# A change to a kernel

A Trainium2 kernel in Tile. Each change is traced through the code before it is run; then its result is given, and at the end why.

## The inputs

From the reference program:

~~~python
D_MODEL = 2048
BATCH = 1
SEQ = 256
DEPTH = 2
CTX_LEN = 256
GRID_W = 64
Q_BLOCK = 128
ROPE_THETA = 10000.0
EPS = 1e-6
GQA_HEADS = 8
GQA_KV_HEADS = 2
GQA_GROUP = GQA_HEADS // GQA_KV_HEADS
GQA_HEAD_DIM = 128
GQA_WIDTH = GQA_HEADS * GQA_HEAD_DIM
MLA_HEADS = 8
MLA_NOPE_DIM = 128
MLA_ROPE_DIM = 64
MLA_QK_DIM = MLA_NOPE_DIM + MLA_ROPE_DIM
MLA_V_DIM = 128
MLA_Q_RANK = 512
MLA_KV_RANK = 512
MLA_WIDTH = MLA_HEADS * MLA_V_DIM
D_MIX = GQA_WIDTH + MLA_WIDTH
IN_SIZES = (GQA_WIDTH, GQA_KV_HEADS * GQA_HEAD_DIM, GQA_KV_HEADS * GQA_HEAD_DIM, GQA_WIDTH,
            MLA_Q_RANK, MLA_KV_RANK, MLA_ROPE_DIM, MLA_WIDTH)
D_IN = GQA_WIDTH + 2 * GQA_KV_HEADS * GQA_HEAD_DIM + GQA_WIDTH + MLA_Q_RANK + MLA_KV_RANK + MLA_ROPE_DIM + MLA_WIDTH
DEPTH_2 = 1
CHUNK = 64
Q_BLOCK_2 = 2 * CHUNK
MIX_WIDTH = D_MODEL
ATTN_WIDTH = MIX_WIDTH // 2
ATTN_HEADS = 8
ATTN_HEAD_DIM = ATTN_WIDTH // ATTN_HEADS
LRU_WIDTH = MIX_WIDTH - ATTN_WIDTH
LRU_BLOCKS = 8
CONV_WIDTH = 4
def setup_inputs(seed=0):
    out = dict(first_inputs(seed))
    for name, value in second_inputs(seed + 1).items():
        if name != "x":
            out[name + "_2"] = value
    return out
def setup_inputs(seed=0):
    import zlib
    import numpy as np
    out = dict(_drawn_inputs(seed))
    spreads = {}
    factors = {'b_ada': 5.084,
     'norm_g': 8.0,
     'q_gain': 8.0,
     'k_gain': 8.0,
     'cq_gain': 8.0,
     'ckv_gain': 8.0,
     'conv_b_2': 3.819,
     'lru_b_a_2': 38.438,
     'lru_b_x_2': 8.0,
     'g_attn_out_2': 2.913,
     'g_lru_out_2': 3.094}
    for name, (base, spread) in spreads.items():
        noise = np.random.default_rng([zlib.crc32(name.encode()), seed]).standard_normal(out[name].shape)
        drawn = base * np.exp(spread * noise) if base else spread * noise
        out[name] = __import__('jax').numpy.asarray(drawn.astype(out[name].dtype))
    for name, factor in factors.items():
        out[name] = (out[name] * factor).astype(out[name].dtype)
    return out
~~~

## The kernel

This version passes the check below. Parts that the changes do not touch are left out, as marked.

~~~python
from contextlib import ExitStack
import concourse.bass as bass
import concourse.tile as tile
from concourse import mybir
from concourse._compat import with_exitstack
F32 = mybir.dt.float32
F32R = mybir.dt.float32r
U32 = mybir.dt.uint32
AF = mybir.ActivationFunctionType
OP = mybir.AluOpType
AX = mybir.AxisListType
PSUM = bass.MemoryType.PSUM
DRAM = bass.MemoryType.DRAM
D = 2048
NK = 16
EPS = 1e-6
NSLAB = 10
@with_exitstack
def body(ctx: ExitStack, tc: tile.TileContext, A, out, taps):
    nc = tc.nc
    V, S, G, T, Q = nc.vector, nc.scalar, nc.gpsimd, nc.tensor, nc.sync
    const = ctx.enter_context(tc.tile_pool(name="const", bufs=1))
    dram = ctx.enter_context(tc.tile_pool(name="dram", bufs=1, space=DRAM))
    small = ctx.enter_context(tc.tile_pool(name="small", bufs=4))
    keepp = ctx.enter_context(tc.tile_pool(name="keepp", bufs=4))
    left, right = ExitStack(), ExitStack()
    c1 = left.enter_context(tc.tile_pool(name="c1", bufs=1))
    wp = left.enter_context(tc.tile_pool(name="wp", bufs=1))
    tmp = left.enter_context(tc.tile_pool(name="tmp", bufs=3))
    slabp = right.enter_context(tc.tile_pool(name="slabp", bufs=NSLAB, side="right"))
    pp = ctx.enter_context(tc.tile_pool(name="pp", bufs=1, space=PSUM))
    def slab(name, dt=F32):
        return slabp.tile([128, 2048], dt, tag="slab", name=name)
    def keep(name, dt=F32):
        return keepp.tile([128, 2048], dt, tag="keep", name=name)
    def view(ap, a, **kw):
        return ap.rearrange(a, **kw)
    def t512(name="t512"):
        return tmp.tile([128, 512], F32, tag="t512", name=name, bufs=7)
    def bank(tag, name):
        return pp.tile([128, 512], F32, tag=tag, name=name, bufs={"g": 4, "m": 3, "a": 1}[tag])
    def tap(name, ap):
        if taps is not None and name in taps:
            Q.dma_start(taps[name], ap)
    def mm(o, l, r, start, stop):
        T.matmul(out=o, lhsT=l, rhs=r, start=start, stop=stop)
    ident = const.tile([128, 128], F32, name="ident")
    Q.dma_start(ident, A["k_ident"])
    ones = c1.tile([128, 128], F32, name="ones")
    V.memset(ones, 1.0)
    trile = c1.tile([128, 128], F32, name="trile")
    Q.dma_start(trile, A["k_trile"])
    trigt = c1.tile([128, 256], F32, name="trigt")
    V.memset(trigt, 1.0)
    Q.dma_start(trigt[:, 128:256], A["k_trigt"])
    cmask = c1.tile([128, 128], F32, name="cmask")
    Q.dma_start(cmask, A["k_cmask"])
    iota16 = c1.tile([128, 16], F32, name="iota16")
    Q.dma_start(iota16, A["k_iota16"])
    ropeA = c1.tile([128, 2, 2, 128], F32, name="ropeA")
    Q.dma_start(ropeA, A["k_ropeA"])
    ropeB = c1.tile([128, 2, 2, 64], F32, name="ropeB")
    Q.dma_start(ropeB, A["k_ropeB"])
    perm = c1.tile([128, 128], F32, name="perm")
    Q.dma_start(perm, A["k_perm"])
    ropeT = c1.tile([128, 2, 256], F32, name="ropeT")
    Q.dma_start(ropeT, A["k_ropeT"])
    mhalf = const.tile([128, 16], F32, name="mhalf")
    V.memset(mhalf, -0.5)
    def bcast(ap_row, n):
        return bass.AP(tensor=ap_row.tensor, offset=ap_row.offset, ap=[[0, 128], [1, n]])
    def rows16(ap_row, n=16):
        return ap_row.rearrange("(k p) -> k p", p=128)
    def rstd_of(ssq, n, k):
        V.tensor_scalar(ssq, ssq, 1.0 / n, EPS, OP.mult, OP.add)
        G.tensor_tensor(ssq, ssq, mhalf[:, 0:k], OP.pow)
    def split_w(w, eng=None):
        hi = wp.tile(list(w.shape), F32R, tag="wh", name="wh", bufs=2)
        lo = wp.tile(list(w.shape), F32R, tag="wl", name="wl", bufs=2)
        S.copy(hi, w)
        (eng or V).tensor_tensor(lo, w, hi.bitcast(F32), OP.subtract)
        return hi, lo
    def load_w(src):
        w = wp.tile(list(src.shape), F32, tag="wf", name="wf", bufs=3)
        Q.dma_start(w, src)
        return w
    cst = c1.tile([128, NK, 32], F32, name="cst")
    V.memset(cst, 0.0)
    crow = c1.tile([48, 128], F32, name="crow")
    Q.dma_start(crow[0:16], A["c"].rearrange("o (k p) -> (o k) p", p=128))
    Q.dma_start(crow[16:32], A["c_ctx"].rearrange("(k p) -> k p", p=128))
    Q.dma_start(crow[32:48], A["c_2"].rearrange("o (k p) -> (o k) p", p=128))
    S.activation(crow, crow, AF.Silu)
    pc = bank("m", "pc")
    T.transpose(pc[:, 0:48], crow, ident[0:48, 0:48])
    V.tensor_copy(cst[:, :, 0], pc[:, 0:16])
    V.tensor_copy(cst[:, :, 1], pc[:, 16:32])
    V.tensor_copy(cst[:, :, 2], pc[:, 32:48])
    mod = [dram.tile([2, 6144], F32, name=f"mod{l}") for l in range(2)] + [dram.tile([1, 12288], F32, name="mod2")]
    def ada_group(l, g):
        for _ in ada_steps(l, g):
            pass
    def ada_steps(l, g):
        wsrc, bsrc = (A["w_ada"][l], A["b_ada"][l]) if l < 2 else (A["w_ada_2"][0], A["b_ada_2"][0])
        c0 = g * 2048
        bt = t512("adab")
        Q.dma_start(bt, bass.AP(tensor=bsrc.tensor, offset=bsrc.offset + c0, ap=[[512, 4], [0, 32], [1, 512]]))
        pa = bank("a", "pa")
        for k in range(NK):
            w = load_w(wsrc[k * 128:(k + 1) * 128, c0:c0 + 2048])
            for j in range(4):
                mm(pa[32 * j:32 * j + 32, :], cst[:, k, :], w[:, j * 512:(j + 1) * 512], k == 0, k == NK - 1)
            if k < NK - 1:
                yield
        ms = t512("adam")
        V.tensor_tensor(ms, pa, bt, OP.add)
        for i, m in enumerate((0, 1) if l < 2 else (2,)):
            S.dma_start(mod[l][i, c0:c0 + 2048].rearrange("(j c) -> j c", c=512),
                        view(ms, "(j m) c -> m j c", m=32)[m])
        yield
    def background():
        for l, gs in ((0, (2,)), (1, (0, 1, 2)), (2, (0, 1, 2, 4, 3, 5))):
            for g in gs:
                yield from ada_steps(l, g)
    bg = background()
    bg_n = [0]
    def tick(n=1):
        for _ in range(n):
            if next(bg, 1) is None:
                bg_n[0] += 1
    def need(n):
        tick(n - bg_n[0])
    def transposed_split(xn, tbs, hi, lo, scale_bias):
        n = len(tbs)
        for kt in range(NK):
# ... lines 136 to 139 left out
            if scale_bias is None:
                S.copy(h, pt[:, 0:n * 128])
                V.tensor_tensor(lw, pt[:, 0:n * 128], h.bitcast(F32), OP.subtract)
            else:
                t = t512("ht")
                for a, b, sc, bi in scale_bias(kt):
                    S.activation(t[:, a:b], pt[:, a:b], AF.Identity, bias=bi, scale=sc)
                V.tensor_copy(h, t[:, 0:n * 128])
                V.tensor_tensor(lw, t[:, 0:n * 128], h.bitcast(F32), OP.subtract)
    class HT:
        def __init__(self, Tn, name):
            self.T = Tn
            self.per = 2048 // Tn
            n = NK // self.per
            self.h = [slab(f"{name}h{i}", F32R) for i in range(n)]
            self.l = [slab(f"{name}l{i}", F32R) for i in range(n)]
        def _v(self, s, kt, a, b):
            o = (kt % self.per) * self.T
            return s[kt // self.per][:, o + a:o + b]
        def hi(self, kt, a=0, b=None):
            return self._v(self.h, kt, a, self.T if b is None else b)
        def lo(self, kt, a=0, b=None):
            return self._v(self.l, kt, a, self.T if b is None else b)
    def mm3(o, ah, al, bh, bl, start, stop):
        mm(o, ah, bh, start, False)
        mm(o, ah, bl, False, False)
        mm(o, al, bh, False, stop)
# ... lines 167 to 179 left out
        for tb in tbs:
            evac(tb, ps[tb][:, 0:n])
    def gemm_tr(w2d, c0, ht, a, b, evac, n=512, nkt=NK, eng=None):
        ps = [bank("g", "pg") for _ in range(n // 128)]
        for kp in range(nkt // 4):
            w = load_w(w2d[kp * 512:(kp + 1) * 512, c0:c0 + n].rearrange("(k p) c -> p k c", p=128))
            tick()
            for k2 in range(2):
                wh, wl = split_w(w[:, 2 * k2:2 * k2 + 2, :], eng)
                for m in range(n // 128):
                    for k in range(2):
                        kt = kp * 4 + k2 * 2 + k
                        sl = slice(m * 128, (m + 1) * 128)
                        mm3(ps[m][:, 0:b - a], wh[:, k, sl], wl[:, k, sl], ht.hi(kt, a, b), ht.lo(kt, a, b),
                            kt == 0, kt == nkt - 1)
        for m in range(n // 128):
            evac(m, ps[m][:, 0:b - a])
    def softmax_rows(ps, n, scale):
        mx = small.tile([128, 2], F32, tag="mx", name="mx")
        V.reduce_max(mx[:, 0:1], ps[:, 0:n], axis=AX.X)
        V.tensor_scalar(mx[:, 0:1], mx[:, 0:1], -scale, None, OP.mult)
        p = t512("P")
        S.activation(p[:, 0:n], ps[:, 0:n], AF.Exp, bias=mx[:, 0:1], scale=scale, accum_out=mx[:, 1:2])
        V.reciprocal(mx[:, 1:2], mx[:, 1:2])
        V.tensor_scalar(p[:, 0:n], p[:, 0:n], mx[:, 1:2], None, OP.mult)
        return p
    def pt_blocks(p, nb, dst):
        pt = bank("m", "ppt")
        for i in range(nb):
            T.transpose(pt[:, i * 128:(i + 1) * 128], p[:, i * 128:(i + 1) * 128], ident)
        S.copy(dst, view(pt[:, 0:nb * 128], "s (b q) -> s b q", q=128))
    ga_row = {}
    xd = dram.tile([512, 2048], F32, name="xd")
    sgd = [dram.tile([128, NK, 512], F32, name=f"sgd{l}") for l in range(2)]
    gains = c1.tile([128, 2, 2, 128], F32, name="gains")
    for l in range(2):
        Q.dma_start(gains[:, l, 0], bcast(A["q_gain"][l], 128))
        Q.dma_start(gains[:, l, 1], bcast(A["k_gain"][l], 128))
    def load_mods(rows, name):
        r = tmp.tile([128, 128], F32, tag="modr", name="modr", bufs=2)
        for i, a in enumerate(rows):
            Q.dma_start(r[i * 16:(i + 1) * 16], a.rearrange("(k p) -> k p", p=128))
        n = 16 * len(rows)
        pt = bank("m", "pmod")
        T.transpose(pt[:, 0:n], r[0:n], ident[0:n, 0:n])
        m = c1.tile([128, len(rows), 16], F32, name=name)
        V.tensor_copy(m, pt[:, 0:n].rearrange("p (a b) -> p a b", b=16))
        return m
    def x_stats(x):
        q = small.tile([128, 1], F32, tag="ssq", name="ssq", bufs=8)
        j = slab("junk")
        S.activation(j, x, AF.Square, accum_out=q)
        return q
    xt = {}
    ssq = {}
    for tb in (2, 3, 0, 1):
        xt[tb] = keep(f"x{tb}")
        src = A["ctx"][0, tb * 128:(tb + 1) * 128] if tb < 2 else A["x"][0, (tb - 2) * 128:(tb - 1) * 128]
        S.dma_start(xt[tb], src)
        ssq[tb] = x_stats(xt[tb])
    for g in range(2):
        ada_group(0, g)
    for l in range(2):
        qtbs = (0, 1, 2, 3) if l == 0 else (2, 3)
        q0 = 0 if l == 0 else 256
        nq = 512 - q0
        w_in = A["w_in"][l]
# ... lines 247 to 253 left out
        for tb in range(4):
            rstd_of(ssq[tb], D, 1)
            if l == 0:
                pass
            else:
                Q.dma_start(xd[tb * 128:(tb + 1) * 128, :], xt[tb])
            xn[tb] = xt[tb]
            V.tensor_scalar(xn[tb], xt[tb], ssq[tb], None, OP.mult)
        transposed_split(xn, range(4), ht.hi, ht.lo,
                         lambda kt: [(0, 256, m[:, 3, kt:kt + 1], m[:, 2, kt:kt + 1]),
                                     (256, 512, m[:, 1, kt:kt + 1], m[:, 0, kt:kt + 1])])
        def ev_g(h0):
            def f(mi, ps):
                t = t512("sg")
                S.activation(t[:, 0:nq], ps, AF.Silu)
                S.dma_start(sgd[l][:, h0 + mi, 0:nq], t[:, 0:nq])
            return f
# ... lines 271 to 275 left out
        krn = tmp.tile([128, 4, 64], F32, tag="krn", name="krn", bufs=1)
        def ev_nat(tb, ps, c0, n):
            o = (tb % 2) * 1024
            k = min(n, 1024 - c0)
            S.copy(nats[tb // 2][:, o + c0:o + c0 + k], ps[:, 0:k])
            if k < n:
                V.tensor_copy(krn[:, tb], ps[:, k:n])
        if l == 0:
            parts = [(0, 364, qtbs), (364, 362, qtbs), (726, 362, qtbs)]
        else:
            parts = [(0, 512, qtbs), (512, 288, (0, 1, 2, 3)), (800, 288, (0, 1, 2, 3))]
        for c0, n, tbs in parts:
            gemm_nat(w_in, 2560 + c0, n, ht, tbs, lambda tb, ps, c0=c0, n=n: ev_nat(tb, ps, c0, n))
        cqT = [keep(f"cqT{i}", F32R) for i in range(2)]
        ckT = [keep(f"ckT{i}", F32R) for i in range(2)]
        cg = [tmp.tile([128, 512], F32, tag="cg", name=f"cg{l}{i}", bufs=2) for i in range(2)]
        Q.dma_start(cg[0], bcast(A["cq_gain"][l], 512))
        Q.dma_start(cg[1], bcast(A["ckv_gain"][l], 512))
        krT = tmp.tile([128, 512], F32, tag="krT", name=f"krT{l}", bufs=1)
        def cview(t, tb):
            return t.rearrange("p (r t) -> p r t", r=4)[:, :, tb * 128:(tb + 1) * 128]
        for tb in range(4):
            for i, dst in ((0, cqT), (1, ckT)):
                if i == 0 and tb not in qtbs:
                    continue
                o = (tb % 2) * 1024 + i * 512
                x = nats[tb // 2][:, o:o + 512]
                sq = small.tile([128, 1], F32, tag="ssq", name="ssq", bufs=8)
                j = t512("junk")
                S.activation(j, x, AF.Square, accum_out=sq)
                rstd_of(sq, 512, 1)
# ... lines 307 to 312 left out
                V.tensor_tensor(cview(dst[1], tb), pv, cview(dst[0], tb).bitcast(F32), OP.subtract)
            kr = t512("kr")
            if tb < 2:
                V.tensor_copy(kr[:, 0:64], krn[:, tb])
            else:
                x = krn[:, tb]
                cc, ss = ropeB[:, tb - 2, 0], ropeB[:, tb - 2, 1]
# ... lines 320 to 331 left out
        def head_norm_rope(ps, nh, gain, tb):
            n = nh * 128
            sq = t512("hsq")
            S.activation(sq[:, 0:n], ps, AF.Square)
            r = small.tile([128, 4], F32, tag="hr", name="hr", bufs=4)
            V.tensor_reduce(r[:, 0:nh], sq[:, 0:n].rearrange("p (h d) -> p h d", d=128), axis=AX.X, op=OP.add)
            rstd_of(r[:, 0:nh], 128, nh)
            x = t512("hx")
            for h in range(nh):
                s = slice(h * 128, (h + 1) * 128)
# ... lines 342 to 347 left out
            def bc(a):
                return a.unsqueeze(1).to_broadcast([128, nh, a.shape[-1]])
# ... lines 350 to 354 left out
        def ev_kv(tb, ps):
            S.copy(vv[:, tb], ps[:, 256:512])
            x = head_norm_rope(ps[:, 0:256], 2, gains[:, l, 1], tb)
            pt = bank("m", "pkt")
            for h in range(2):
                T.transpose(pt[:, h * 128:(h + 1) * 128], x[:, h * 128:(h + 1) * 128], ident)
            S.copy(kT[:, :, tb * 128:(tb + 1) * 128], pt[:, 0:256].rearrange("p (h t) -> p h t", h=2))
        gemm_nat(w_in, 1024, 512, ht, range(4), ev_kv)
        def ev_q(i):
            def f(tb, ps):
                x = head_norm_rope(ps, 4, gains[:, l, 0], tb)
                pt = bank("m", "pqt")
                for h in range(4):
                    T.transpose(pt[:, h * 128:(h + 1) * 128], x[:, h * 128:(h + 1) * 128], ident)
                S.copy(qT[i].rearrange("p (h t) -> p h t", h=4)[:, :, tb * 128:(tb + 1) * 128],
                       pt.rearrange("p (h t) -> p h t", h=4))
            return f
# ... lines 372 to 374 left out
        def emit_y(ps, h, nh, a, n):
            sg = t512("sgl")
            sgv = sg[:, 0:nh * n].rearrange("p (h t) -> p h t", h=nh)
            Q.dma_start(sgv, sgd[l][:, h:h + nh, a - q0:a - q0 + n])
            y = t512("y")
            V.tensor_tensor(y[:, 0:nh * n], ps[:, 0:nh * n], sg[:, 0:nh * n], OP.mult)
            yv = y[:, 0:nh * n].rearrange("p (h t) -> p h t", h=nh)
            dh = yt.h[h // 4].rearrange("p (k t) -> p k t", k=4)[:, h % 4:h % 4 + nh, a:a + n]
            dl = yt.l[h // 4].rearrange("p (k t) -> p k t", k=4)[:, h % 4:h % 4 + nh, a:a + n]
            S.copy(dh, yv)
            V.tensor_tensor(dl, yv, dh.bitcast(F32), OP.subtract)
        for kvh in range(2):
            for qb in qtbs:
                nb = 2 if qb < 2 else 4
                for h2 in range(2):
                    pts = tmp.tile([128, 4, 256], F32, tag="mpt", name="pts", bufs=2)
# ... lines 391 to 401 left out
        def split_uq(w):
            hi = wp.tile([128, 2, 384], F32R, tag="wh", name="wh", bufs=2)
            lo = wp.tile([128, 2, 384], F32R, tag="wl", name="wl", bufs=2)
            wv = w.rearrange("p k (h c) -> p k h c", c=192)
            for a, b, c0, c1 in ((0, 256, 0, 128), (256, 384, 128, 192)):
                hv, lv = [t[:, :, a:b].rearrange("p k (h c) -> p k h c", h=2) for t in (hi, lo)]
                S.copy(hv, wv[:, :, :, c0:c1])
                V.tensor_tensor(lv, wv[:, :, :, c0:c1], hv.bitcast(F32), OP.subtract)
            return hi, lo
        def cs(t, r, a, b):
            return t[:, r * 512 + a:r * 512 + b]
        for hp in range(4):
# ... lines 414 to 429 left out
            mm(pt[:, 0:256], perm, x, True, True)
            t = t512("rt")
            V.tensor_tensor(t[:, 0:256], pt[:, 0:256], ropeT[:, 1], OP.mult)
            V.tensor_tensor(t[:, 256:512], x, ropeT[:, 0], OP.mult)
# ... lines 434 to 452 left out
            for i in range(2):
                h = hp * 2 + i
                rb = slice(64 * i, 64 * i + 64)
                for qp in sorted({qb // 2 for qb in qtbs}):
                    nb = 2 if qp == 0 else 4
                    pts = tmp.tile([128, 4, 256], F32, tag="mpt", name="mpt", bufs=2)
                    for j in range(2):
# ... lines 460 to 470 left out
                    emit_y(po, 8 + h, 1, qp * 256, 256)
        gr = {}
        need(16 + 48 * l)
        for r in ((0, 1) if l == 0 else (0,)):
            gr[r] = slab(f"gr{r}")
            Q.dma_start(gr[r], bcast(md[r, 4096:6144], 2048))
        xo = {}
        ssqp = {}
        for tb in qtbs:
            xo[tb] = keep(f"xo{tb}")
            if l == 0:
                src = A["ctx"][0, tb * 128:(tb + 1) * 128] if tb < 2 else A["x"][0, (tb - 2) * 128:(tb - 1) * 128]
            else:
                src = xd[tb * 128:(tb + 1) * 128, :]
            Q.dma_start(xo[tb], src)
            ssqp[tb] = small.tile([128, 4], F32, tag="ssqp", name="ssqp", bufs=8)
        def ev_out(c):
            def f(tb, ps):
                s = slice(c * 512, (c + 1) * 512)
                t = t512("ro")
                V.tensor_tensor(t, ps, gr[1 if tb < 2 else 0][:, s], OP.mult)
                V.tensor_tensor(xo[tb][:, s], xo[tb][:, s], t, OP.add)
                S.activation(t, xo[tb][:, s], AF.Square, accum_out=ssqp[tb][:, c:c + 1])
            return f
# ... lines 495 to 497 left out
        for tb in qtbs:
            ssq[tb] = small.tile([128, 1], F32, tag="ssq", name="ssq", bufs=8)
            V.tensor_reduce(ssq[tb], ssqp[tb], axis=AX.X, op=OP.add)
        xt = xo
        for tb in qtbs:
            tap(f"x{l}_{tb}", xt[tb])
    xt = {tb - 2: xt[tb] for tb in (2, 3)}
    ssq = {tb - 2: ssq[tb] for tb in (2, 3)}
    need(64 + 32)
    fg = slab("fg")
    Q.dma_start(fg, bcast(A["final_g"], 2048))
    m2d = mod[2]
    def m2row(i):
        return m2d[0, i * 2048:(i + 1) * 2048]
    m2 = load_mods([m2row(0), m2row(1), A["g_mix_2"][0]], "m2")
    V.scalar_tensor_tensor(m2[:, 1], m2[:, 1], 1.0, m2[:, 2], OP.add, OP.mult)
    xn = {}
    for tb in range(2):
        rstd_of(ssq[tb], D, 1)
        V.scalar_tensor_tensor(xt[tb], xt[tb], ssq[tb], fg, OP.mult, OP.mult)
        q = x_stats(xt[tb])
        rstd_of(q, D, 1)
        xn[tb] = slab(f"xn{tb}")
        V.tensor_scalar(xn[tb], xt[tb], q, None, OP.mult)
    ht = HT(256, "h2")
    transposed_split(xn, range(2), ht.hi, ht.lo, lambda kt: [(0, 256, m2[:, 1, kt:kt + 1], m2[:, 0, kt:kt + 1])])
    w_in = A["w_in_2"][0]
    pcr = c1.tile([80, 128], F32, name="pcr")
# ... lines 526 to 528 left out
    pt = bank("m", "pch")
    T.transpose(pt[:, 0:80], pcr, ident[0:80, 0:80])
    pch = c1.tile([128, 10, 8], F32, name="pch")
    V.tensor_copy(pch, pt[:, 0:80].rearrange("p (a b) -> p a b", b=8))
    bfr = c1.tile([128, 8], F32, name="bfr")
    Q.dma_start(bfr, bcast(A["b_f_2"][0], 8))
    def log1p_exp_neg_abs(dst, x, shape, name):
        z = small.tile(shape, F32, tag=name + "z", name=name + "z", bufs=1)
        s = small.tile(shape, F32, tag=name + "s", name=name + "s", bufs=1)
        s2 = small.tile(shape, F32, tag=name + "q", name=name + "q", bufs=1)
# ... lines 539 to 550 left out
    spl = c1.tile([128, 8], F32, name="spl")
    log1p_exp_neg_abs(spl, pch[:, 7], [128, 8], "lam")
    mneg = c1.tile([128, 8], F32, name="mneg")
# ... lines 554 to 559 left out
    def ev_lx(n0):
        def f(mi, ps):
            n = n0 + mi
            lxp = t512("lxp")
            V.memset(lxp[:, 0:3], 0.0)
            S.copy(lxp[:, 3:259], ps)
            o = xc[:, n * 256:(n + 1) * 256]
            V.tensor_scalar(o, lxp[:, 0:256], pch[:, 0, n:n + 1], pch[:, 4, n:n + 1], OP.mult, OP.add)
            for i in range(1, 4):
                V.scalar_tensor_tensor(o, lxp[:, i:i + 256], pch[:, i, n:n + 1], o, OP.mult, OP.add)
        return f
    for c in range(2):
        gemm_tr(w_in, 3080 + c * 512, ht, 0, 256, ev_lx(4 * c))
    wa = wp.tile([128, 8, 128], F32, tag="wf", name="wf", bufs=3)
    Q.dma_start(wa, A["lru_w_a_2"][0].rearrange("n i j -> i n j"))
    wx = wp.tile([128, 8, 128], F32, tag="wf", name="wf", bufs=3)
# ... lines 576 to 587 left out
    S.activation(ii, ra, AF.Tanh, scale=-1.0)
# ... lines 589 to 597 left out
    def ev_ly(n0):
        def f(mi, ps):
            n = n0 + mi
            S.activation(ly[:, n * 256:(n + 1) * 256], ps, AF.Gelu_apprx_tanh)
        return f
# ... lines 603 to 609 left out
    lf = c1.tile([128, 2, 8], F32, name="lf")
    fx = c1.tile([128, 2, 8], F32, name="fx")
    for tb in range(2):
# ... lines 613 to 619 left out
    def ev_qk(dst, n0):
        def f(mi, ps):
            S.copy(dst[:, (n0 + mi) * 256:(n0 + mi + 1) * 256], ps)
        return f
# ... lines 624 to 628 left out
    for h in range(8):
        pts = tmp.tile([128, 4, 256], F32, tag="mpt", name="mpt", bufs=2)
        for qb in range(2):
            nk = (qb + 1) * 128
            L = t512("L")[:, 0:256].rearrange("p (a b) -> p a b", b=128)
            V.tensor_scalar(L[:, qb], trile, lf[:, qb, h:h + 1], None, OP.mult)
            ps = bank("g", "pS")
            mm(ps[:, 0:nk], q2[:, h * 256 + qb * 128:h * 256 + qb * 128 + 128], k2[:, h * 256:h * 256 + nk], True, False)
            if qb == 0:
                mm(ps[:, 0:128], L[:, 0], trigt[:, 128:256], False, True)
            else:
                V.tensor_scalar(L[:, 0], ones, lf[:, 0, h:h + 1], None, OP.mult)
                mm(ps[:, 0:256], L[:, 1], trigt, False, False)
                mm(ps[:, 0:128], L[:, 0], trigt[:, 128:256], False, True)
            d = slice(qb * 128, (qb + 1) * 128)
            V.tensor_tensor(ps[:, d], ps[:, d], cmask, OP.add)
            p = softmax_rows(ps, nk, 128 ** -0.5)
            pt_blocks(p, qb + 1, pts[:, 0:qb + 1, d])
        po = bank("m", "po")
        mm(po[:, 0:256], v2[0][:, h * 128:(h + 1) * 128], pts[:, 0], True, False)
        mm(po[:, 128:256], v2[1][:, h * 128:(h + 1) * 128], pts[:, 1, 128:256], False, True)
        S.copy(at2[:, h * 256:(h + 1) * 256], po[:, 0:256])
        sq = t512("sq2")
        S.activation(sq[:, 0:256], po[:, 0:256], AF.Square)
        mm(pn[:, 0:256], ones, sq[:, 0:256], h == 0, h == 7)
    pn2 = bank("g", "pn2")
    for n in range(8):
        sq = t512("sq3")
        S.activation(sq[:, 0:256], lgT[:, n * 256:(n + 1) * 256], AF.Square)
        mm(pn2[:, 0:256], ones, sq[:, 0:256], n == 0, n == 7)
    yt = HT(256, "y2")
    for i, (src, pnn) in enumerate(((at2, pn), (lgT, pn2))):
        v = t512("nv")
        r = t512("nr")
        V.tensor_scalar(v[:, 0:256], pnn[:, 0:256], 1.0 / 1024, EPS, OP.mult, OP.add)
        S.activation(r[:, 0:256], v[:, 0:256], AF.Sqrt)
        V.reciprocal(r[:, 0:256], r[:, 0:256])
        V.tensor_tensor(r[:, 256:512], r[:, 0:256], r[:, 0:256], OP.mult)
        V.tensor_tensor(r[:, 256:512], r[:, 256:512], v[:, 0:256], OP.mult)
        V.tensor_scalar(r[:, 256:512], r[:, 256:512], -0.5, 1.5, OP.mult, OP.add)
        V.tensor_tensor(r[:, 0:256], r[:, 0:256], r[:, 256:512], OP.mult)
        for n in range(8):
            t = t512("nt")
            V.scalar_tensor_tensor(t[:, 0:256], src[:, n * 256:(n + 1) * 256], pch[:, 8 + i, n:n + 1], r[:, 0:256],
                                   OP.mult, OP.mult)
            kt = i * 8 + n
            S.copy(yt.hi(kt), t[:, 0:256])
            V.tensor_tensor(yt.lo(kt), t[:, 0:256], yt.hi(kt).bitcast(F32), OP.subtract)
    need(64 + 48)
    gr1 = slab("gr1")
    Q.dma_start(gr1, bcast(m2row(2), 2048))
    ssqp = [small.tile([128, 4], F32, tag="ssqp", name="ssqp", bufs=8) for _ in range(2)]
    def ev_out2(c):
        def f(tb, ps):
            s = slice(c * 512, (c + 1) * 512)
            t = t512("ro")
            V.tensor_tensor(t, ps, gr1[:, s], OP.mult)
            V.tensor_tensor(xt[tb][:, s], xt[tb][:, s], t, OP.add)
            S.activation(t, xt[tb][:, s], AF.Square, accum_out=ssqp[tb][:, c:c + 1])
        return f
    for c in range(4):
        gemm_nat(A["w_out_2"][0], c * 512, 512, yt, (0, 1), ev_out2(c))
    for tb in range(2):
        tap(f"x2_{tb}", xt[tb])
    need(64 + 96)
    sbc = slab("sbc")
    Q.dma_start(sbc, bcast(m2row(4), 2048))
    gbc = slab("gbc")
    Q.dma_start(gbc, bcast(A["g_ffn_2"][0], 2048))
    V.scalar_tensor_tensor(sbc, sbc, 1.0, gbc, OP.add, OP.mult)
    shb = slab("shb")
    Q.dma_start(shb, bcast(m2row(3), 2048))
    h2 = {}
    for tb in range(2):
        q = small.tile([128, 1], F32, tag="ssq", name="ssq", bufs=8)
        V.tensor_reduce(q, ssqp[tb], axis=AX.X, op=OP.add)
        rstd_of(q, D, 1)
        h2[tb] = keep(f"h2{tb}")
        V.scalar_tensor_tensor(h2[tb], xt[tb], q, sbc, OP.mult, OP.mult)
        V.tensor_tensor(h2[tb], h2[tb], shb, OP.add)
        tap(f"h2f_{tb}", h2[tb])
    ht = HT(256, "h3")
    transposed_split(h2, range(2), ht.hi, ht.lo, None)
    kk = slab("kk")
    kkT = [kk[:, 0:1024], kk[:, 1024:2048]]
    for j, nm in enumerate(("peer_k1_2", "peer_k2_2")):
        w = load_w(A[nm][0].rearrange("h n d -> n h d"))
        for hq in range(2):
            pt = bank("m", "pkk")
            for i in range(4):
                T.transpose(pt[:, i * 128:(i + 1) * 128], w[:, hq * 4 + i, :], ident)
            S.copy(kkT[j][:, hq * 512:(hq + 1) * 512], pt)
    qpT = [slab("qpT0"), slab("qpT1")]
    def ev_qp(n0):
        def f(mi, ps):
            n = n0 + mi
            S.copy(qpT[n // 8][:, (n % 8) * 256:(n % 8 + 1) * 256], ps)
        return f
    eu = [const.tile([128, 128], U32, name=f"eu{tb}") for tb in range(2)]
    ei = [const.tile([128, 2, 128], F32, name=f"ei{tb}") for tb in range(2)]
    wr = [const.tile([128, 128], F32, name=f"wr{tb}") for tb in range(2)]
    dots = [const.tile([128, 128], F32, name=f"dots{tb}") for tb in range(2)]
    iota = const.tile([128, 128], F32, name="iota")
    Q.dma_start(iota, A["k_iota"])
    def top16(src, n, vals, idx):
        rep = t512("rep")[:, 0:256]
        V.max(vals[:, 0:8], src)
        V.max_index(idx[:, 0:8], vals[:, 0:8], src)
        V.match_replace(rep[:, 0:n], vals[:, 0:8], src, -3.0e38)
        V.max(vals[:, 8:16], rep[:, 0:n])
        V.max_index(idx[:, 8:16], vals[:, 8:16], rep[:, 0:n])
    def route(tb, h):
        ps = bank("m", "psc")
        for j in range(2):
            n = 2 * h + j
            mm(ps[:, j * 128:(j + 1) * 128], qpT[n // 8][:, (n % 8) * 256 + tb * 128:(n % 8) * 256 + tb * 128 + 128],
               kkT[j][:, h * 128:(h + 1) * 128], True, True)
        sc = t512("sc")[:, 0:256]
        S.copy(sc, ps[:, 0:256])
        vv = small.tile([128, 48], F32, tag="tv", name="tv", bufs=2)
        ix = small.tile([128, 48], U32, tag="ti", name="ti", bufs=2)
        xf = small.tile([128, 64], F32, tag="tf", name="tf", bufs=2)
        top16(sc[:, 0:128], 128, vv[:, 0:16], ix[:, 0:16])
        top16(sc[:, 128:256], 128, vv[:, 16:32], ix[:, 16:32])
        cand = t512("cand")[:, 0:256].rearrange("p (a b) -> p a b", b=16)
        G.tensor_tensor(cand, vv[:, 0:16].unsqueeze(2).to_broadcast([128, 16, 16]),
                        vv[:, 16:32].unsqueeze(1).to_broadcast([128, 16, 16]), OP.add)
        top16(cand.rearrange("p a b -> p (a b)"), 256, vv[:, 32:48], ix[:, 32:48])
        V.tensor_copy(xf[:, 0:32], ix[:, 0:32])
        ab = small.tile([128, 32], U32, tag="tab", name="tab", bufs=2)
        V.tensor_scalar(ab[:, 0:16], ix[:, 32:48], 4, None, OP.logical_shift_right)
        V.tensor_scalar(ab[:, 16:32], ix[:, 32:48], 15, None, OP.bitwise_and)
        V.tensor_copy(xf[:, 32:64], ab)
        oh = t512("oh")[:, 0:256].rearrange("p (a b) -> p a b", b=16)
        hs = slice(h * 16, (h + 1) * 16)
        for j in range(2):
            V.tensor_tensor(oh, iota16.unsqueeze(1).to_broadcast([128, 16, 16]),
                            xf[:, 32 + 16 * j:48 + 16 * j].unsqueeze(2).to_broadcast([128, 16, 16]), OP.is_equal)
            G.tensor_tensor(oh, oh, xf[:, 16 * j:16 * j + 16].unsqueeze(1).to_broadcast([128, 16, 16]), OP.mult)
            V.tensor_reduce(ei[tb][:, j, hs], oh, axis=AX.X, op=OP.add)
        V.scalar_tensor_tensor(eu[tb][:, hs], ei[tb][:, 0, hs], 128.0, ei[tb][:, 1, hs], OP.mult, OP.add)
        nm = small.tile([128, 2], F32, tag="nm", name="nm", bufs=2)
        V.tensor_scalar(nm[:, 0:1], vv[:, 32:33], -1.0, None, OP.mult)
        S.activation(wr[tb][:, hs], vv[:, 32:48], AF.Exp, bias=nm[:, 0:1], accum_out=nm[:, 1:2])
        V.reciprocal(nm[:, 1:2], nm[:, 1:2])
        V.tensor_scalar(wr[tb][:, hs], wr[tb][:, hs], nm[:, 1:2], None, OP.mult)
    pu, pvv = A["peer_u_2"][0], A["peer_v_2"][0]
    def u_dots(tb, h):
        for i in range(h * 16, h * 16 + 16):
            t = slab("ug")
            G.indirect_dma_start(out=t[:, :], out_offset=None, in_=pu,
                                 in_offset=bass.IndirectOffsetOnAxis(ap=eu[tb][:, i:i + 1], axis=0))
            V.tensor_tensor_reduce(t, t, h2[tb], 1.0, 0.0, OP.mult, OP.add, dots[tb][:, i:i + 1])
    for c in range(4):
        gemm_tr(A["peer_w_q_2"][0], c * 512, ht, 0, 256, ev_qp(4 * c), eng=G)
        if c:
            u_dots(0, 2 * c - 2)
        route(0, 2 * c)
        if c:
            u_dots(0, 2 * c - 1)
        route(0, 2 * c + 1)
    for h in range(8):
        route(1, h)
        if h == 1 or h == 4:
            u_dots(0, 6 + (h == 4))
    left.close()
    left = ExitStack()
    a0p = left.enter_context(tc.tile_pool(name="a0p", bufs=1))
    ohp = left.enter_context(tc.tile_pool(name="ohp", bufs=4))
    def act_steps(tb, pool, out, pool_share):
        S.activation(dots[tb], dots[tb], AF.Gelu_apprx_tanh)
        V.tensor_tensor(dots[tb], dots[tb], wr[tb], OP.mult)
        pt = bank("m", "paT")
        for i, src in enumerate((dots[tb], ei[tb][:, 0], ei[tb][:, 1])):
            T.transpose(pt[:, i * 128:(i + 1) * 128], src, ident)
        aT = ohp.tile([128, 3, 128], F32, tag="aT", name="aT", bufs=1)
        V.tensor_copy(aT, pt[:, 0:384].rearrange("p (a b) -> p a b", a=3))
        out.append(pool.tile([128, 128, 128], F32, name=f"A{tb}"))
        yield
        for t0 in range(0, 128, 4):
            pA = bank("m", "pA")
            o2 = ohp.tile([128, 4, 128], F32, tag="o2", name="o2", bufs=2)
            o1 = ohp.tile([128, 4, 128], F32, tag="o1", name="o1", bufs=2)
            if pool_share(t0 // 4):
                for t in range(4):
                    G.tensor_scalar(o2[:, t], iota, aT[:, 2, t0 + t:t0 + t + 1], None, OP.is_equal)
            else:
                V.tensor_tensor(o2, iota.unsqueeze(1).to_broadcast([128, 4, 128]),
                                aT[:, 2, t0:t0 + 4].unsqueeze(2).to_broadcast([128, 4, 128]), OP.is_equal)
            for t in range(4):
                V.tensor_scalar(o1[:, t], iota, aT[:, 1, t0 + t:t0 + t + 1], aT[:, 0, t0 + t:t0 + t + 1],
                                OP.is_equal, OP.mult)
                mm(pA[:, t * 128:(t + 1) * 128], o2[:, t], o1[:, t], True, True)
            S.copy(out[tb][:, :, t0:t0 + 4], pA.rearrange("p (t i) -> p i t", t=4))
            yield
    At = []
    a0 = act_steps(0, a0p, At, lambda i: True)
    next(a0)
    for h in range(8):
        u_dots(1, h)
        for _ in range(4):
            next(a0, None)
    right.close()
    right = ExitStack()
    a1p = right.enter_context(tc.tile_pool(name="a1p", bufs=1, side="right"))
    vp = right.enter_context(tc.tile_pool(name="vp", bufs=2, side="right"))
    y = {0: [bank("g", "y0") for _ in range(4)]}
    nacc = [0, 0]
    def v_chunk(c, tbs):
        vf = keep("vf")
        Q.dma_start(vf, pvv[c * 128:(c + 1) * 128, :])
        ah = ohp.tile([128, 256], F32R, tag="ah", name="ah", bufs=2)
        al = ohp.tile([128, 256], F32R, tag="al", name="al", bufs=2)
        for tb in tbs:
            s = slice(tb * 128, (tb + 1) * 128)
            S.copy(ah[:, s], At[tb][:, c, :])
            V.tensor_tensor(al[:, s], At[tb][:, c, :], ah[:, s].bitcast(F32), OP.subtract)
        for j2 in range(2):
            vh = vp.tile([128, 1024], F32R, tag="vh", name="vh")
            vl = vp.tile([128, 1024], F32R, tag="vl", name="vl")
            x = vf[:, j2 * 1024:(j2 + 1) * 1024]
            S.copy(vh, x)
            V.tensor_tensor(vl, x, vh.bitcast(F32), OP.subtract)
            for tb in tbs:
                s = slice(tb * 128, (tb + 1) * 128)
                for j in range(2):
                    n = slice(j * 512, (j + 1) * 512)
                    mm3(y[tb][j2 * 2 + j], ah[:, s], al[:, s], vh[:, n], vl[:, n], nacc[tb] == 0, nacc[tb] == 127)
        for tb in tbs:
            nacc[tb] += 1
    for _ in act_steps(1, a1p, At, lambda i: i % 3 == 2):
        pass
    y[1] = [bank("m", "y1") for _ in range(3)] + [bank("a", "y1")]
    for c in range(128):
        v_chunk(c, (0, 1))
    def finish(tb):
        gr, gf = [], []
        q4 = small.tile([128, 4], F32, tag="ssqp", name="ssqp", bufs=8)
        for j in range(4):
            s = slice(j * 512, (j + 1) * 512)
            g = vp.tile([128, 512], F32, tag="fg", name="fg", bufs=2)
            Q.dma_start(g, bcast(m2row(5)[s], 512))
            if taps:
                t = vp.tile([128, 512], F32, tag="ft", name="ft", bufs=2)
                V.tensor_copy(t, y[tb][j])
                if f"peer_{tb}" in taps:
                    Q.dma_start(taps[f"peer_{tb}"][:, s], t)
            t = vp.tile([128, 512], F32, tag="ft", name="ft", bufs=2)
            V.tensor_tensor(t, y[tb][j], g, OP.mult)
            V.tensor_tensor(xt[tb][:, s], xt[tb][:, s], t, OP.add)
            S.activation(t, xt[tb][:, s], AF.Square, accum_out=q4[:, j:j + 1])
        q = small.tile([128, 1], F32, tag="ssq", name="ssq", bufs=8)
        V.tensor_reduce(q, q4, axis=AX.X, op=OP.add)
        rstd_of(q, D, 1)
        for j in range(4):
            s = slice(j * 512, (j + 1) * 512)
            g = vp.tile([128, 512], F32, tag="fg", name="fg", bufs=2)
            Q.dma_start(g, bcast(A["g_final_2"][s], 512))
            t = vp.tile([128, 512], F32, tag="ft", name="ft", bufs=2)
            V.scalar_tensor_tensor(t, xt[tb][:, s], q, g, OP.mult, OP.mult)
            S.dma_start(out[0, tb * 128:(tb + 1) * 128, s], t)
    finish(0)
    finish(1)
    right.close()
    left.close()
_INS = ["x", "c", "ctx", "c_ctx", "w_ada", "b_ada", "norm_g", "w_in", "q_gain", "k_gain", "cq_gain", "ckv_gain", "w_uq",
        "w_ukv", "w_out", "final_g", "c_2", "w_ada_2", "b_ada_2", "g_mix_2", "w_in_2", "b_f_2", "conv_w_2", "conv_b_2",
        "lru_w_a_2", "lru_b_a_2", "lru_w_x_2", "lru_b_x_2", "lru_lambda_2", "g_attn_out_2", "g_lru_out_2", "w_out_2",
        "g_ffn_2", "peer_w_q_2", "peer_k1_2", "peer_k2_2", "peer_u_2", "peer_v_2", "g_final_2"]
def _constants():
    import numpy as np
    f = np.float32
    def rope(rot):
        t = np.arange(256)
        n = rot // 4
        inv = f(10000.0) ** (-np.arange(n, dtype=f) / f(n))
        ang = np.concatenate([(t // 64).astype(f)[:, None] * inv[None], (t % 64).astype(f)[:, None] * inv[None]], -1)
        c, s = np.cos(ang).astype(f), np.sin(ang).astype(f)
        cc, ss = np.concatenate([c, c], -1), np.concatenate([-s, s], -1)
        return np.ascontiguousarray(np.stack([cc, ss], 1).reshape(2, 128, 2, rot).transpose(1, 0, 2, 3))
    i = np.arange(128)
    return {
        "k_ident": np.eye(128, dtype=f),
        "k_trile": (i[:, None] <= i[None]).astype(f),
        "k_trigt": (i[:, None] > i[None]).astype(f),
        "k_cmask": np.where(i[None] <= i[:, None], 0.0, -1e30).astype(f),
        "k_iota": np.tile(np.arange(128, dtype=f), (128, 1)),
        "k_iota16": np.tile(np.arange(16, dtype=f), (128, 1)),
        "k_ropeA": rope(128),
        "k_ropeB": rope(64),
        "k_perm": np.ascontiguousarray((i[:, None] ^ 32 == i[None]).astype(f)),
        "k_ropeT": np.ascontiguousarray(np.tile(rope(64).transpose(3, 2, 1, 0).reshape(64, 2, 256), (2, 1, 1))),
    }
def build(arrays, taps=None):
    import concourse.bacc as _bacc
    nc = _bacc.Bacc("TRN2", target_bir_lowering=False, num_devices=1)
    A = {k: nc.dram_tensor(f"in_{k}_dram", a.shape, mybir.dt.from_np(a.dtype), kind="ExternalInput").ap()
         for k, a in arrays.items()}
    out = nc.dram_tensor("out_0_dram", (1, 256, 2048), F32, kind="ExternalOutput").ap()
    tp = None
    if taps:
        tp = {k: nc.dram_tensor("tap_" + k, s, F32, kind="ExternalOutput").ap() for k, s in taps.items()}
    with tile.TileContext(nc) as tc:
        body(tc, A, out, tp)
    return nc
def kernel(**inputs):
    import numpy as _np
    from concourse.bass_utils import run_bass_kernel_spmd as _run
    arrays = {n: _np.ascontiguousarray(inputs[n]) for n in _INS}
    arrays.update(_constants())
    nc = build(arrays)
    r = _run(nc, [{f"in_{k}_dram": a for k, a in arrays.items()}], core_ids=[0])
    return r.results[0]["out_0_dram"]
~~~

## The check

Each version is built for the chip and then run in the instruction-level simulator with its race detector on. The run must end, and the outputs must be finite and agree with the reference within bounds. A version can fail by a data race, a semaphore race, a deadlock, NaN or inf, wrong values, a read of memory that it has not written, or a refusal by the build. The simulator fills memory that was never written with NaN and refuses most reads of bytes that still belong to an earlier tile. Tile gives a tile its slot at its first write; tiles of one tag take their slots in the order in which the code first writes them, while other ready work may be reordered; a deadlock over slots is found when the kernel is built.

## Change 1, to the kernel above

~~~diff
--- before.py
+++ after.py
@@ -14,7 +14,7 @@
 D = 2048
 NK = 16
 EPS = 1e-6
-NSLAB = 10
+NSLAB = 9
 @with_exitstack
 def body(ctx: ExitStack, tc: tile.TileContext, A, out, taps):
     nc = tc.nc
@@ -730,8 +730,11 @@
     dots = [const.tile([128, 128], F32, name=f"dots{tb}") for tb in range(2)]
     iota = const.tile([128, 128], F32, name="iota")
     Q.dma_start(iota, A["k_iota"])
+    rtp = right.enter_context(tc.tile_pool(name="rtp", bufs=2, side="right"))
+    def t256(name):
+        return rtp.tile([128, 256], F32, tag="t256", name=name, bufs=5)
     def top16(src, n, vals, idx):
-        rep = t512("rep")[:, 0:256]
+        rep = t256("rep")
         V.max(vals[:, 0:8], src)
         V.max_index(idx[:, 0:8], vals[:, 0:8], src)
         V.match_replace(rep[:, 0:n], vals[:, 0:8], src, -3.0e38)
@@ -743,14 +746,14 @@
             n = 2 * h + j
             mm(ps[:, j * 128:(j + 1) * 128], qpT[n // 8][:, (n % 8) * 256 + tb * 128:(n % 8) * 256 + tb * 128 + 128],
                kkT[j][:, h * 128:(h + 1) * 128], True, True)
-        sc = t512("sc")[:, 0:256]
+        sc = t256("sc")
         S.copy(sc, ps[:, 0:256])
         vv = small.tile([128, 48], F32, tag="tv", name="tv", bufs=2)
         ix = small.tile([128, 48], U32, tag="ti", name="ti", bufs=2)
         xf = small.tile([128, 64], F32, tag="tf", name="tf", bufs=2)
         top16(sc[:, 0:128], 128, vv[:, 0:16], ix[:, 0:16])
         top16(sc[:, 128:256], 128, vv[:, 16:32], ix[:, 16:32])
-        cand = t512("cand")[:, 0:256].rearrange("p (a b) -> p a b", b=16)
+        cand = t256("cand").rearrange("p (a b) -> p a b", b=16)
         G.tensor_tensor(cand, vv[:, 0:16].unsqueeze(2).to_broadcast([128, 16, 16]),
                         vv[:, 16:32].unsqueeze(1).to_broadcast([128, 16, 16]), OP.add)
         top16(cand.rearrange("p a b -> p (a b)"), 256, vv[:, 32:48], ix[:, 32:48])
@@ -759,7 +762,7 @@
         V.tensor_scalar(ab[:, 0:16], ix[:, 32:48], 4, None, OP.logical_shift_right)
         V.tensor_scalar(ab[:, 16:32], ix[:, 32:48], 15, None, OP.bitwise_and)
         V.tensor_copy(xf[:, 32:64], ab)
-        oh = t512("oh")[:, 0:256].rearrange("p (a b) -> p a b", b=16)
+        oh = t256("oh").rearrange("p (a b) -> p a b", b=16)
         hs = slice(h * 16, (h + 1) * 16)
         for j in range(2):
             V.tensor_tensor(oh, iota16.unsqueeze(1).to_broadcast([128, 16, 16]),
@@ -776,21 +779,20 @@
     def u_dots(tb, h):
         for i in range(h * 16, h * 16 + 16):
             t = slab("ug")
-            G.indirect_dma_start(out=t[:, :], out_offset=None, in_=pu,
-                                 in_offset=bass.IndirectOffsetOnAxis(ap=eu[tb][:, i:i + 1], axis=0))
+            with tc.high_priority():
+                G.indirect_dma_start(out=t[:, :], out_offset=None, in_=pu,
+                                     in_offset=bass.IndirectOffsetOnAxis(ap=eu[tb][:, i:i + 1], axis=0))
             V.tensor_tensor_reduce(t, t, h2[tb], 1.0, 0.0, OP.mult, OP.add, dots[tb][:, i:i + 1])
     for c in range(4):
         gemm_tr(A["peer_w_q_2"][0], c * 512, ht, 0, 256, ev_qp(4 * c), eng=G)
         if c:
             u_dots(0, 2 * c - 2)
-        route(0, 2 * c)
+        with tc.high_priority():
+            route(0, 2 * c)
         if c:
             u_dots(0, 2 * c - 1)
-        route(0, 2 * c + 1)
-    for h in range(8):
-        route(1, h)
-        if h == 1 or h == 4:
-            u_dots(0, 6 + (h == 4))
+        with tc.high_priority():
+            route(0, 2 * c + 1)
     left.close()
     left = ExitStack()
     a0p = left.enter_context(tc.tile_pool(name="a0p", bufs=1))
@@ -823,8 +825,15 @@
             yield
     At = []
     a0 = act_steps(0, a0p, At, lambda i: True)
+    u_dots(0, 6)
+    with tc.high_priority():
+        route(1, 0)
+    u_dots(0, 7)
     next(a0)
     for h in range(8):
+        if h < 7:
+            with tc.high_priority():
+                route(1, h + 1)
         u_dots(1, h)
         for _ in range(4):
             next(a0, None)
~~~

### Trace

1. The diff, hunk by hunk.
 - `NSLAB = 9`: tag `slab` on the right side loses one 8 KiB slot.
 - `rtp`: new right-side pool, tag `t256`, `bufs=5`, 1 KiB each.
 - `top16`: `rep` moves from `t512` to `t256`.
 - `route`: `sc`, `cand` and `oh` move to `t256`.
 - `u_dots`: the gather is put under `tc.high_priority()`.
 - First loop: `route(0, ...)` under high priority. The `route(1, h)` loop and its two `u_dots(0, 6)`, `u_dots(0, 7)` are removed.
 - After `left.close()`: `u_dots(0, 6)`, `route(1, 0)`, `u_dots(0, 7)`, then `route(1, h + 1)` for h = 0..6 before each `u_dots(1, h)`.

2. Space. The slab pool shrinks from 10 x 8192 = 81920 B to 73728 B per partition. `rtp` adds 5 x 1024 = 5120 B. The right side is 3072 B smaller at its fullest, so no shortage comes from this, and the pools nest inside `right` in stack order.

3. Can the five `t256` slots lock? One route first-writes sc, rep (three times), cand and oh. `sc` lives across two `rep` tiles, `cand` across the third, and `oh` stands alone. At most two or three are live at once. With five slots in write order the next one always waits on a tile whose readers are already written. No lock here.

4. Slab tag in the PEER phase. `ht = HT(256, "h3")` has `per = 8`, n = 2, so 4 slabs. `kk` is 1 and `qpT` is 2, total 7. That leaves 2 slots for `ug` instead of 3. Each `ug` is written by the gather, read by `tensor_tensor_reduce`, and released. Two slots rotate with no cycle.

5. Does nine suffice in earlier phases that the diff does not show? In the layer loop, `emit_y` indexes `yt.h[h // 4].rearrange("p (k t) -> p k t", k=4)`, with token slices up to a + n = 512. So `yt` is built for 512 tokens: `self.per = 2048 // Tn` = 4 and `n = NK // self.per` = 4. It holds 4 slabs in `h` and 4 in `l`, 8 in total. The constructor call itself is left out; the indexing fixes its shape.

6. Which of these 8 are written? GQA calls fill heads 0..7, h // 4 = 0, 1. MLA calls `emit_y(po, 8 + h, 1, ...)` with h = 0..7, so 8..15, h // 4 = 2, 3. All eight slabs have had their first write by the end of MLA. Eight of nine slots are taken.

7. Next, for l = 0: `for r in ((0, 1) if l == 0 else (0,))` runs `gr[r] = slab(f"gr{r}")` and a DMA into each.
 - `gr[0]` takes slot 9 of 9, once earlier tenants are released.
 - `gr[1]` needs a tenth slot. Under the old count it was exactly 8 + 2 = 10.

8. Could a `yt` slab or `gr[0]` be free by then? `ev_out(c)` computes `s = slice(c * 512, (c + 1) * 512)` and fills `xo[tb]`, so the output projection runs in four 512-column chunks. Its calling lines (495 to 497) are left out, and so is gemm_nat in part. `yt` holds the gated outputs for all 16 contraction tiles. A projection over 2048 inputs reads all of them for every chunk, and no printed line reads `yt` in this phase otherwise. So all eight are last read by chunk c = 3.

9. Run of the chunks at l = 0, qtbs = (0, 1, 2, 3), with tag `g` holding 4 PSUM banks.
 - c = 0: the four token blocks fill the four `g` banks. `ev_out(0)` for tb = 0 executes `gr[1 if tb < 2 else 0]`, which is `gr[1]`. Its DMA has no slot, so the evacuation cannot run and the banks of tb 0 and 1 stay held.
 - c = 1: four new banks are wanted, and those of tb 0 and 1 stay held.
 - c = 3 therefore never finishes. The `yt` slabs are not released, and `gr[0]` is still wanted by its own later chunks.
 
 The cycle is: `gr[1]` waits for a slab; every slab waits for c = 3; c = 3 waits for PSUM; PSUM waits for `gr[1]`. Reordering ready work cannot break it, since it runs through data and slots only. High priority appears only much later in the program.

10. A similar squeeze may occur earlier. `ht` in the layer loop is read with 512-token slices, again 8 slabs, while `nats[0]` and `nats[1]` (2048 wide each) are written. Their allocation is left out, so nothing is charged to it; a lock there would be the same kind.

11. The moved `route(1, ...)`: what does it read after `left.close()`? `ident`, `mhalf`, `iota`, `ei`, `eu` and `wr` are in `const`; `kk` and `qpT` are right-side slabs; `vv`, `ix`, `xf`, `ab` and `nm` are in `small`. One operand is different: `iota16.unsqueeze(1)`, with `iota16 = c1.tile([128, 16], F32, name="iota16")`, and `c1` belongs to `left`.

12. What lands on those bytes? `a0p` opens at the base that `c1` had, and `A0` is 128 x 128 x 4 = 65536 B. If `c1` lies in declaration order, `iota16` follows ones 512, trile 512, trigt 1024 and cmask 512, so it starts at byte 2560, float 640. That is A0[i=5, t=0..15]. The h = 0 trip of `next(a0, None)` writes t0 = 0, 4, 8, 12 there, and `route(1, 2)` at h = 1 reads `iota16` after them in the code. This is a read of a closed pool's tile. How it would surface is left open.

13. Other legality: `rep`, `sc`, `cand` and `oh` stay SBUF fp32, so GpSimd touches no PSUM; the Trainium skill's PSUM page forbids only that. `psc` is copied out by ScalarE first.

14. Weighing. The slab shortage sits in layer 0 and is found when slots are assigned at build. It holds on every schedule, resting on left-out lines only for the projection call. The `iota16` read after `left.close()` comes later in the code. The forecast is a slot deadlock at build, with the `iota16` read as the runner-up.

Verdict before the run: it deadlocks (chance of passing: 3 in 100).

### Result

The version deadlocked.

~~~text
DeadlockException: Deadlock detected!
Tile cg10_8630 (needed by I-8632, InstDMACopy from kernel.py::292) is waiting for a slot of tag 'cg' of pool 'tmp' (bufs=2); all of that tag's slots are held by cg00_2446, cg01_2447.
Tile nat1_1641 (needed by I-1908, InstTensorCopy from kernel.py::280) is waiting for a slot of tag 'slab' of pool 'slabp' (bufs=9); all of that tag's slots are held by h0h0_365, h0h1_366, h0h2_367, h0h3_368, h0l0_369, h0l1_370, h0l2_371, h0l3_372, nat0_1640.
Tile wh_1986 (needed by I-1988, InstTensorCopy from kernel.py::80) is waiting for a slot of tag 'wh' (without tag= or offset=, a tile's tag is its name) of pool 'wp' (bufs=2); all of that tag's slots are held by wh_1922, wh_1950.
Tile pg_1912 (needed by I-1938, InstMatmult from kernel.py::46) is waiting for a slot of tag 'g' of pool 'pp' (bufs=4); all of that tag's slots are held by pg_1645, pg_1646, pg_1910, pg_1911.
Tile wf_2108 (needed by I-2109, InstDMACopy from kernel.py::85) is waiting for a slot of tag 'wf' (without tag= or offset=, a tile's tag is its name) of pool 'wp' (bufs=3); all of that tag's slots are held by wf_1978, wf_2042, wf_2106.
If the tiles on a line above must be live at the same time, raise bufs= for their tag or give some of them another tag.
  line 948, in kernel: nc = build(arrays)
  line 940, in build: with tile.TileContext(nc) as tc:
~~~

## Trying a fix

Step 10's squeeze: `nat1_1641` wants a `slab` slot while eight `h0h`/`h0l` slabs and `nat0_1640` hold all nine. Ten are needed, with `t256` cut from the tenth to save space. Steps 11 and 12 also found `iota16` read after `left.close()`; `iota` holds the same values.

~~~diff
--- before.py
+++ after.py
@@ -15,5 +15,5 @@
 NK = 16
 EPS = 1e-6
-NSLAB = 9
+NSLAB = 10
 @with_exitstack
 def body(ctx: ExitStack, tc: tile.TileContext, A, out, taps):
@@ -731,7 +731,10 @@
     iota = const.tile([128, 128], F32, name="iota")
     Q.dma_start(iota, A["k_iota"])
-    rtp = right.enter_context(tc.tile_pool(name="rtp", bufs=2, side="right"))
+    rt = slab("rt")
+    rt_n = [0]
     def t256(name):
-        return rtp.tile([128, 256], F32, tag="t256", name=name, bufs=5)
+        o = (rt_n[0] % 8) * 256
+        rt_n[0] += 1
+        return rt[:, o:o + 256]
     def top16(src, n, vals, idx):
         rep = t256("rep")
@@ -766,5 +769,5 @@
         hs = slice(h * 16, (h + 1) * 16)
         for j in range(2):
-            V.tensor_tensor(oh, iota16.unsqueeze(1).to_broadcast([128, 16, 16]),
+            V.tensor_tensor(oh, iota[:, 0:16].unsqueeze(1).to_broadcast([128, 16, 16]),
                             xf[:, 32 + 16 * j:48 + 16 * j].unsqueeze(2).to_broadcast([128, 16, 16]), OP.is_equal)
             G.tensor_tensor(oh, oh, xf[:, 16 * j:16 * j + 16].unsqueeze(1).to_broadcast([128, 16, 16]), OP.mult)
~~~

Ten slabs let layer 0 hold `ht`, both `nats` and later `yt` with two `gr`. The right side returns to 81920 B. In the PEER phase `h3`, `kk`, `qpT` and `rt` hold eight slabs, leaving two for `ug`, as the change had. The eight slices reuse bytes under tracked dependencies, and `iota` outlives `left`. The remaining risk is the new scheduling under high priority and an unseen use of a closed tile. Chance of passing: 85 in 100.

The patched version passed the check.

The run confirms ten slabs, `t256` as slices of `rt`, and the `iota` read together; the patched version was not run on a chip. The `iota` edit was tested by no run alone, so a refusal of the `iota16` read stays unproven. The patch cures the fault for the check. It gives up `NSLAB = 9` and the separate pool `rtp`; the moved routes and the priorities stay. The load of `iota16` now has no reader in the printed code.

## Why change 1 failed

The rule is the message's own: tiles that must be live together under one tag need that many `bufs`. Here the left-out allocations of layer 0 ask for 8 + 2 = 10. The tenth slot protected the same lines in the original passing kernel.

The patch supplies that slot again. The `h0` slabs cannot be released earlier, because `gemm_nat(w_in, 1024, 512, ht, range(4), ev_kv)` still reads them after the stalled parts.

On a chip. The build stops while the instructions are being ordered, so no program exists and nothing reaches a chip.

The trace in hindsight. The outcome was forecast by a wrong cause: steps 7 to 9 blame `gr[1]` beside eight `yt` slabs, but the build stopped earlier, at `nat1` beside eight `h0` slabs. The `gr` cycle was not reached; it rests on left-out projection lines. Step 14 is false in "only for the projection call": the constructor call of `yt` and the GQA calls of `emit_y` are left out too.

Step 10 met the real place and charged nothing, since the allocation of `nats` is left out.

Step 11 is false in "ident, mhalf, iota": the failing version's `route` reads none of them; of the constants it reads only `iota16`. It also lists `eu` as read, but `route` only writes it; `u_dots` reads it.

Step 12 is right that `iota16` is read after the pool that holds it is closed, and unconfirmed in how that would surface. Its numbers recount (2560 B, float 640), but the layout is assumed. The failing build stopped before the simulator ran, and the patched version no longer reads the tile.

Steps 3 and 4 recount correctly, and so does the difference of 3072 B in step 2. Its "at its fullest" holds only while `slabp` is open: later `a1p` and `vp` take 65536 + 16384 + 8192 = 90112 B on the right side, which the change leaves as it was.

Step 13 is false in "forbids only that": the Trainium skill's PSUM page also rules out, for example, DMA access to PSUM and two engines at once on one bank and quadrant. That GpSimd touches no PSUM in `route` is true.

To carry over. When a change lowers the slot count of a tag shared across a whole kernel, count the tiles live together in every phase that uses the tag, starting with the earliest, not only in the phase the change edits.
